# A change to a kernel

A Trainium2 kernel in Tile for eight cores. Each change is traced through the code before it is run; then its result is given, and at the end why.

## The inputs

From the reference program:

~~~python
D_MODEL = 1024
BATCH = 1
SEQ = 1024
DEPTH = 1
ATT_HEADS = 6
ATT_HEAD_DIM = 64
ATT_WIDTH = ATT_HEADS * ATT_HEAD_DIM
IDX_HEADS = 4
IDX_DIM = 64
TOPK_MAX = 256
QBLOCK = 32
POOL_GROUPS = 4
POOL_GROUP_DIM = 64
POOL_WIDTH = POOL_GROUPS * POOL_GROUP_DIM
POOL_WINDOWS = (2, 4, 8, 16)
GLA_HEADS = 4
GLA_DK = 48
GLA_DV = 96
GLA_KEY_WIDTH = GLA_HEADS * GLA_DK
GLA_VAL_WIDTH = GLA_HEADS * GLA_DV
GLA_GATE_RANK = 16
GLA_TAU = 16.0
GLA_CHUNK = 64
MIX_WIDTH = ATT_WIDTH + POOL_WIDTH + GLA_VAL_WIDTH
EPS = 1e-6
IN_SPLITS = (
    ATT_WIDTH, ATT_WIDTH, ATT_WIDTH, ATT_WIDTH,
    IDX_HEADS * IDX_DIM, IDX_DIM, IDX_HEADS,
    POOL_WIDTH, POOL_WIDTH,
    GLA_KEY_WIDTH, GLA_KEY_WIDTH, GLA_VAL_WIDTH,
    GLA_GATE_RANK, GLA_VAL_WIDTH,
)
IN_WIDTH = sum(IN_SPLITS)
kernel_name = "hybrid_dsa_pool_gla_parallel"
_drawn_inputs = setup_float32
def setup_float32(seed: int = 0) -> dict:
    key = jax.random.key(0)
    ks = jax.random.split(key, 12)
    f32 = jnp.float32
    x = jax.random.normal(ks[0], (BATCH, SEQ, D_MODEL), f32)
    norm_g = 1.0 + 0.05 * jax.random.normal(ks[1], (DEPTH, D_MODEL), f32)
    w_in = jax.random.normal(ks[2], (DEPTH, D_MODEL, IN_WIDTH), f32) * D_MODEL ** -0.5
    att_q_gain = 1.0 + 0.05 * jax.random.normal(ks[3], (DEPTH, ATT_HEAD_DIM), f32)
    att_k_gain = 1.0 + 0.05 * jax.random.normal(ks[4], (DEPTH, ATT_HEAD_DIM), f32)
    pool_w = jax.random.normal(ks[5], (DEPTH, POOL_GROUPS, POOL_GROUP_DIM, POOL_GROUP_DIM), f32) * POOL_GROUP_DIM ** -0.5
    pool_scale = 1.0 + 0.1 * jax.random.normal(ks[6], (DEPTH, POOL_WIDTH), f32)
    gla_w_gate = jax.random.normal(ks[7], (DEPTH, GLA_GATE_RANK, GLA_KEY_WIDTH), f32) * GLA_GATE_RANK ** -0.5
    gla_b_gate = 0.1 * jax.random.normal(ks[8], (DEPTH, GLA_KEY_WIDTH), f32)
    gla_out_gain = 1.0 + 0.05 * jax.random.normal(ks[9], (DEPTH, GLA_DV), f32)
    w_out = jax.random.normal(ks[10], (DEPTH, MIX_WIDTH, D_MODEL), f32) * MIX_WIDTH ** -0.5
    return {"x": x, "norm_g": norm_g, "w_in": w_in, "att_q_gain": att_q_gain,
            "att_k_gain": att_k_gain, "pool_w": pool_w, "pool_scale": pool_scale,
            "gla_w_gate": gla_w_gate, "gla_b_gate": gla_b_gate,
            "gla_out_gain": gla_out_gain, "w_out": w_out}
def setup_float32(seed=0):
    import zlib
    import numpy as np
    out = dict(_drawn_inputs(seed))
    spreads = {}
    factors = {'att_q_gain': 8.0,
     'att_k_gain': 8.0,
     'gla_b_gate': 3.658,
     'gla_out_gain': 3.138,
     'pool_scale': 3.318}
    for name, (base, spread) in spreads.items():
        noise = np.random.default_rng([zlib.crc32(name.encode()), seed]).standard_normal(out[name].shape)
        drawn = base * np.exp(spread * noise) if base else spread * noise
        out[name] = __import__('jax').numpy.asarray(drawn.astype(out[name].dtype))
    for name, factor in factors.items():
        out[name] = (out[name] * factor).astype(out[name].dtype)
    return out
def setup_inputs():
    return {k: jnp.asarray(v).astype(jnp.bfloat16) for k, v in setup_float32(0).items()}
~~~

## The kernel

This version passes the check below. Parts that the changes do not touch are left out, as marked.

~~~python
import numpy as np
import concourse.bass as bass
import concourse.tile as tile
from concourse import mybir, masks
from concourse.kernels.custom_comms.operand import DstId, remote_transfer
from concourse.libnrt import (
    TRN2_NUM_CORES_PER_NODE,
    PhysicalAddress,
    get_dma_mask_from_physical,
    logical_to_physical_core_id,
)
DBG = ()
BF = mybir.dt.bfloat16
F32 = mybir.dt.float32
ALU = mybir.AluOpType
ACT = mybir.ActivationFunctionType
AX = mybir.AxisListType
GROUPS = [list(range(8))]
NEG = -1.0e30
NBIS = 11
EPS = 1e-6
WINDOWS = (2, 4, 8, 16)
def input_shard_spec():
    return {"x": (None, ("core_a", "core_b", "hbm"), None)}
def _tables():
    import ml_dtypes
    bf = ml_dtypes.bfloat16
    p = np.arange(128)
    small = np.zeros((8, 128, 91), np.float32)
    band = np.zeros((8, 128, 8, 128), np.float32)
    for c in range(8):
        t = c * 128 + p
        small[c, :, 0] = t
        small[c, :, 1] = np.where(t < 256, -1e29, 3e38)
        below = 1.001 / np.sqrt(np.maximum(t - 254.0, 1.0))
        width = below + 1.001 / 16
        small[c, :, 74] = width / 2 - below
        small[c, :, 75:91] = width[:, None] * 2.0 ** -(np.arange(16) + 1.0)
        for cp in range(8):
            small[c, :, 2 + cp] = 0.0 if cp < c else NEG
            for j in range(8):
                small[c, :, 10 + cp * 8 + j] = 1.0 if cp < j < c else 0.0
        for g, w in enumerate(WINDOWS):
            for tt in range(128):
                cnt = min(c * 128 + tt + 1, w)
                for s in range(tt - w + 1, tt + 1):
                    if s >= 0:
                        band[c, s, g, tt] += 1.0 / cnt
                    elif c > 0:
                        band[c, 128 + s, 4 + g, tt] += 1.0 / cnt
                band[c, tt, g, tt] -= 1.0
    s = p[:, None]
    t = p[None, :]
    mats = np.zeros((128, 4, 128), np.float32)
    mats[:, 0] = ((s <= t).astype(np.float32) - (s <= 63)) / 16
    mats[:, 1] = (s <= t) / 16.0
    mats[:, 2] = -mats[:, 0]
    mats[:, 3] = (s > t) / 16.0
    tri = (s <= t).astype(np.float32)
    return small, band.astype(bf), mats, tri.astype(bf)
def _routes(node_id_4):
    phys = [logical_to_physical_core_id(lg, node_id_4, trn_type="TRN2") for lg in range(TRN2_NUM_CORES_PER_NODE)]
    res = {}
    for lg, ps in enumerate(phys):
        root = phys[lg - lg % 8]
        res[ps] = (lg % 8, root, get_dma_mask_from_physical(ps, root) & 0xFFFF)
    return res
def kernel(tc, ins, outs):
    nc = tc.nc
    V, S, G, T = nc.vector, nc.scalar, nc.gpsimd, nc.tensor
# ... lines 71 to 77 left out
    mats_d = nc.inline_tensor(mats_np, name="matstab")
    tri_d = nc.inline_tensor(tri_np, name="tritab")
    E = mybir.EngineType
    with tc.sbuf_pool(name="sb", bufs=1) as sb, tc.psum_pool(name="ps", bufs=1) as ps, \
            tc.manual_schedule(engines={E.PE, E.Activation, E.DVE, E.SP}):
        def t_(shape, dt, name):
            return sb.tile(shape, dt, name=name)
        def big(dt=F32, shape=(128, 1024)):
            return ps.tile(list(shape), dt, name="bigp", tag="bigp", bufs=3)
        def sml(shape, dt=F32):
            return ps.tile(list(shape), dt, name="smlp", tag="smlp", bufs=2)
        def dbg(name, ap, dt=None):
            if name in DBG:
                d = nc.dram_tensor("dbg_" + name, list(ap.shape), dt or F32)
                nc.sync.dma_start(out=d[:], in_=ap)
# ... lines 93 to 96 left out
        def wtile(n, name):
            return sb.tile([128, 8, n], BF, name=name, tag=name)
        def wload(w, o, c0, n):
            nc.sync.dma_start(out=w[:, :, o:o + n], in_=w_in[:, c0:c0 + n].rearrange("(k p) c -> p k c", p=128))
# ... lines 101 to 108 left out
        w_k = wtile(384, "w_k")
        wload(w_k, 0, 384, 384)
        spid = nc.sync.partition_id()
        small = t_([128, 91], F32, "small")
# ... lines 113 to 117 left out
        for half in range(2):
# ... lines 119 to 126 left out
        ident = t_([128, 128], BF, "ident")
# ... lines 128 to 130 left out
        iota = sb.tile([128, 1024], F32, name="iota", tag="iota")
# ... lines 132 to 134 left out
        half = t_([128, 1], F32, "half")
        V.memset(half[:], 0.5)
        mhalf = t_([128, 8], F32, "mhalf")
# ... lines 138 to 145 left out
        ggr = t_([128, 32], BF, "ggr")
# ... lines 147 to 151 left out
        A = t_([128, 4, 128], BF, "A")
        gst = t_([128, 326], F32, "gst")
        gcf = t_([128, 8], F32, "gcf")
        def warm_pe(n, o=None):
            o = big() if o is None else o
            for _ in range(n):
                T.matmul(o[:, 0:512], zeros[:, 0:128], zeros[:], start=True, stop=True)
        warm_pe(5)
        junk = sb.tile([128, 1024], BF, name="junk", tag="junk")
        ssq = t_([128, 1], F32, "ssq")
        rstd = t_([128, 1], F32, "rstd")
        hr = t_([128, 1], F32, "hr")
        rsc = t_([128, 1], F32, "rsc")
        r64 = t_([128, 1], F32, "r64")
        xh = t_([128, 8, 128], BF, "xh")
# ... lines 167 to 196 left out
        def pj(o, w, c0, n, xs, first, last):
            for k in range(8):
                T.matmul(o, xs[:, k, :], w[:, k, c0:c0 + n], start=(first and k == 0), stop=(last and k == 7))
        def proj(o, w, c0, n):
            pj(o, w, c0, n, xh, True, True)
        def gather(dst, src, pat, stream=None):
            with tc.collective(replica_groups=GROUPS, shared_outs=[dst], sems=1, stream=stream) as cc:
                (recv,) = cc.sems
                inc = cc.remote_dma_broadcast_einops(dst, src, remote_sem=recv, repeat=pat)
                cc.wait_inc(recv, inc, acquire=[dst])
        pik = big(shape=(128, 68))
        piq_ = big()
        ikr = t_([128, 128], BF, "ikr")
        ikT = t_([128, 128], BF, "ikT")
        iw = t_([128, 4], F32, "iw")
        gab = t_([128, 192], F32, "gab")
        gmn = t_([128, 192], F32, "gmn")
        ggT = t_([32, 128], BF, "ggT")
        pj(pik[:], w_idx, 256, 68, xh, True, False)
        pj(piq_[:, 0:256], w_idx, 0, 256, xh, True, False)
        pgg = sml([128, 16])
        proj(pgg[:], w_gg, 0, 16)
        S.activation(ggr[:, 0:16], pgg[:], ACT.Copy, scale=rstd[:])
        pj(pik[:], w_idx, 256, 68, xl, False, True)
        V.tensor_scalar(ikr[:, 0:64], pik[:, 0:64], rstd[:], None, ALU.mult)
        V.scalar_tensor_tensor(ikr[:, 64:128], pik[:, 0:64], rstd[:], ikr[:, 0:64], ALU.mult, ALU.subtract)
        S.copy(iw[:], pik[:, 64:68])
        tpg = sml([32, 128], BF)
        T.transpose(tpg[:], ggr[:], ident[:])
        S.copy(ggT[:], tpg[:])
        for k in range(4):
            T.matmul(piq_[:, 0:256], xl[:, k, :], w_idx[:, k, 0:256], start=False, stop=False)
        tpk = sml([128, 128], BF)
        T.transpose(tpk[:], ikr[:], ident[:])
        V.tensor_copy(ikT[:], tpk[:])
        for k in range(4, 8):
            T.matmul(piq_[:, 0:256], xl[:, k, :], w_idx[:, k, 0:256], start=False, stop=(k == 7))
        pgz = sml([128, 192])
        T.matmul(pgz[:], ggT[0:17, :], wg[:], start=True, stop=True)
        ikall = t_([128, 8, 128], BF, "ikall")
        with tc.high_priority():
            gather(ikall[:], ikT[:], "R p f -> S p R f")
        w_v = wtile(384, "w_v")
        V.tensor_copy(w_v[0:1, 0, 0:1], ikT[0:1, 0:1])
        wload(w_v, 0, 768, 384)
        w_gla = wtile(768, "w_gla")
        wload(w_gla, 0, 2372, 768)
        w_q = wtile(384, "w_q")
        wload(w_q, 0, 0, 384)
        mats = t_([128, 4, 128], F32, "mats")
        nc.sync.dma_start(out=mats[:], in_=mats_d[:])
        triones = t_([128, 1024], BF, "triones")
        G.memset(triones[:, 128:1024], 1.0)
        tri = triones[:, 0:128]
        nc.sync.dma_start(out=tri, in_=tri_d[:])
        w_puz = wtile(512, "w_puz")
        wload(w_puz, 0, 1860, 512)
# ... lines 254 to 256 left out
        for e in range(2):
            nc.sync.dma_start(out=pw[e * 64:e * 64 + 64, :, e * 64:e * 64 + 64],
                              in_=ins["pool_w"][0].rearrange("(j e) c d -> e c j d", e=2)[e])
        mixb = t_([128, 256], BF, "mixb")
        nc.sync.dma_start(out=mixb[:], in_=ins["pool_scale"][0].partition_broadcast(128))
        ogain = t_([128, 96], BF, "ogain")
        nc.sync.dma_start(out=ogain[:], in_=ins["gla_out_gain"][0].partition_broadcast(128))
        iqr = t_([128, 4, 2, 2, 64], BF, "iqr")
        piq = piq_[:, 0:256].rearrange("p (h d) -> p h d", h=4)
        for dup in range(2):
            S.copy(iqr[:, :, 0, dup, :], piq)
        for dup in range(2):
            V.tensor_sub(iqr[:, :, 1, dup, :], piq, iqr[:, :, 0, dup, :])
        S.activation(gab[:], pgz[:], ACT.Abs)
        S.copy(gmn[:], pgz[:])
        G.tensor_scalar(gmn[:], gmn[:], 0.0, None, ALU.min)
        S.activation(gab[:], gab[:], ACT.Exp, scale=-1.0)
        S.activation(gab[:], gab[:], ACT.Ln, bias=1.0)
        G.tensor_tensor(glog[:, :, 0:48], gmn[:].rearrange("p (h d) -> p h d", h=4), gab[:].rearrange("p (h d) -> p h d", h=4), ALU.subtract)
        iqT = t_([128, 8, 128], BF, "iqT")
        pkv = big()
        for k in range(4):
            T.matmul(pkv[:, 0:384], xh[:, k, :], w_k[:, k, :], start=(k == 0), stop=False)
        for q in range(2):
            tpq = sml([128, 4, 128], BF)
            for i in range(4):
                T.transpose(tpq[:, i, :], iqr[:, 2 * q + i // 2, i % 2, :, :].rearrange("p a d -> p (a d)"), ident[:])
            V.tensor_copy(iqT[:, q * 4:q * 4 + 4, :], tpq[:])
        for k in range(4, 8):
            T.matmul(pkv[:, 0:384], xh[:, k, :], w_k[:, k, :], start=False, stop=(k == 7))
        V.tensor_scalar(hr[:], rstd[:], 0.5, None, ALU.mult)
        V.tensor_scalar(rsc[:], rstd[:], 48 ** -0.5, None, ALU.mult)
        V.scalar_tensor_tensor(r64[:], rstd[:], 1.0 / 64, rstd[:], ALU.mult, ALU.mult)
        ksq = t_([128, 6, 64], F32, "ksq")
        S.activation(ksq[:].rearrange("p h d -> p (h d)"), pkv[:, 0:384], ACT.Square)
        cneg = sb.tile([128, 1024], F32, name="cneg", tag="cneg")
        V.tensor_scalar(cneg[:], iota[:], small[:, 0:1], NEG, ALU.is_gt, ALU.mult)
        qkg = t_([128, 1], F32, "qkg")
        V.scalar_tensor_tensor(qkg[:], qg[:], 0.125, kg[:], ALU.mult, ALU.mult)
        km = t_([128, 6], F32, "km")
        V.reduce_sum(km[:], ksq[:], axis=AX.X)
        V.tensor_scalar(km[:], km[:], r64[:], EPS, ALU.mult, ALU.add)
        with tc.high_priority():
            G.tensor_tensor(km[:], km[:], mhalf[:, 0:6], ALU.pow)
        kr = t_([128, 6, 64], BF, "kr")
        score = t_([128, 1024], F32, "score")
        ikflat = ikall[:].rearrange("p r f -> p (r f)")
        sps = {}
        def s_mm(h):
            sps[h] = sp = big()
            for c in range(2):
                for l in range(2):
                    T.matmul(sp[:, c * 512:(c + 1) * 512], iqT[:, 2 * h + l, :], ikflat[:, c * 512:(c + 1) * 512], start=(l == 0), stop=(l == 1))
        rls = {}
        def s_relu(h):
            rls[h] = sb.tile([128, 1024], F32, name="rl", tag="rl", bufs=3)
            S.activation(rls[h][:], sps[h][:], ACT.Relu)
        su = sb.tile([128, 1024], F32, name="su", tag="su")
        def s_acc(h):
            if h == 0:
                V.tensor_scalar(su[:], rls[h][:], iw[:, 0:1], None, ALU.mult)
            else:
                V.scalar_tensor_tensor(su[:], rls[h][:], iw[:, h:h + 1], su[:], ALU.mult, ALU.add)
        s_mm(0)
        s_mm(1)
        s_relu(0)
        s_relu(1)
        s_acc(0)
        s_mm(2)
        s_relu(2)
        s_acc(1)
        s_mm(3)
        s_relu(3)
        s_acc(2)
        for k in range(8):
            T.matmul(pkv[:, 512:896], xh[:, k, :], w_v[:, k, :], start=(k == 0), stop=(k == 7))
        S.activation(warm[:], ones_f[:], ACT.Exp)
        s_acc(3)
        ssc = t_([128, 1], F32, "ssc")
        S.activation(junk[:], su[:], ACT.Square, accum_out=ssc[:])
        sroot = t_([128, 1], F32, "sroot")
        with tc.high_priority():
            G.tensor_tensor(sroot[:], ssc[:], half[:], ALU.pow)
        V.tensor_add(score[:], su[:], cneg[:])
        V.tensor_scalar(km[:], km[:], rstd[:], None, ALU.mult)
        V.tensor_tensor(kr[:], pkv[:, 0:384].rearrange("p (h d) -> p h d", h=6), km[:].unsqueeze(2).to_broadcast([128, 6, 64]), ALU.mult)
        F = {}
        def p_k():
            F["tpk3"] = tpk3 = sml([128, 3, 128], BF)
            for j in range(3):
                T.transpose(tpk3[:, j, :], kr[:, 2 * j:2 * j + 2, :].rearrange("p h d -> p (h d)"), ident[:])
        def f_v():
            S.activation(vview[:, :, 0:64], pkv[:, 512:896].rearrange("p (h d) -> p h d", h=6), ACT.Copy, scale=rstd[:])
        def f_k():
            S.copy(kv[:, 0:384].rearrange("p (j f) -> p j f", j=3), F["tpk3"][:])
            with tc.high_priority():
                gather(KV[:], kv[:], "R p f -> S p R f", "kv")
        KV = t_([128, 8, 774], BF, "KV")
        zz = sb.tile([128, 1024], BF, name="zz", tag="bh", bufs=2)
        sgn = t_([128, 1], F32, "sgn")
        G.tensor_scalar(zz[:], score[:], 0.0, None, ALU.is_equal)
        KT = KV[:, :, 0:384]
        VA = KV[:, :, 384:774]
        dbg("score", score[:])
        gqk = t_([128, 2, 192], F32, "gqk")
        gv = t_([128, 4, 96], BF, "gv")
        def p_g():
            F["pg"] = pg = big()
            warm_pe(4, pg)
            proj(pg[:, 512:896], w_gla, 0, 384)
            proj(pg[:, 0:384], w_gla, 384, 384)
        def f_gq():
            S.activation(gqk[:, 0, :], F["pg"][:, 512:704], ACT.Copy, scale=rsc[:])
            S.activation(gqk[:, 1, :], F["pg"][:, 704:896], ACT.Copy, scale=rstd[:])
        def f_sign():
            S.activation(junk[:], score[:], ACT.Sign, accum_out=sgn[:])
            with tc.high_priority():
                G.tensor_scalar(qb[:], sgn[:], 2.0 ** -101, 256.0 * 2.0 ** -100, ALU.mult, ALU.add)
        def f_gv():
            S.activation(gv[:].rearrange("p h d -> p (h d)"), F["pg"][:, 0:384], ACT.Copy, scale=rstd[:])
        eb = t_([128, 4, 192], F32, "eb")
        def p_mats():
            F["pb"] = pb = big()
            for m in range(4):
                o0 = (m // 2) * 512 + (m % 2) * 192
                T.matmul(pb[:, o0:o0 + 192], mats[:, m, :], glog[:, :, 0:48], start=True, stop=True)
        def f_eb():
            S.activation(eb[:].rearrange("p (b m) f -> p b (m f)", b=2), F["pb"][:].rearrange("p (b f) -> p b f", b=2)[:, :, 0:384], ACT.Exp)
            with tc.high_priority():
                for m in (3, 2, 0, 1):
                    G.tensor_tensor(qk_t[:, m, :, 0:48], gqk[:, m // 2, :].rearrange("p (h d) -> p h d", h=4), eb[:, m, :].rearrange("p (h d) -> p h d", h=4), ALU.mult)
        def p_state():
            F["pS"] = pS = sml([128, 196])
            for h in range(4):
                j, e = h // 2, h % 2
                T.matmul(pS[e * 64:e * 64 + 64, j * 96:j * 96 + 96], qk_t[:, 3, h, :], gv[:, h, :], start=True, stop=True)
            for j in range(2):
                T.matmul(pS[:, 192 + j:193 + j], glog[:, 2 * j:2 * j + 2, :], ones_f[:], start=True, stop=True)
        def f_state():
            pS = F["pS"]
            S.copy(gst[:, 0:192], pS[:, 0:192])
            S.activation(gst[:, 192:194], pS[:, 192:194], ACT.Copy, scale=1.0 / 16)
        GS = t_([128, 8, 326], F32, "GS")
        def f_gsgather():
            with tc.high_priority():
                gather(GS[:], gst[:], "R p f -> S p R f", "gs")
        qkT = t_([128, 1, 2, 128], BF, "qkT")
        def p_qkt():
            F["tpt"] = tpt = sml([128, 6, 128], BF)
            for i in range(3):
                for j in range(2):
                    T.transpose(tpt[:, (4, 0, 2)[i] + j, :], qk_t[:, (2, 0, 1)[i], 2 * j:2 * j + 2, :].rearrange("p h d -> p (h d)"), ident[:])
        def f_qkt():
            tpt = F["tpt"]
            ktv = ktT[:].rearrange("p (j e) f -> p j e f", e=2)
            for e in range(2):
                S.copy(ktv[e * 64:e * 64 + 64, :, e, :], tpt[e * 64:e * 64 + 64, 4:6, :])
        def f_qkt2():
            S.copy(qkT[:, 0], F["tpt"][:, 0:2, :])
            qiv = qiT[:].rearrange("p (j e) f -> p j e f", e=2)
            for e in range(2):
                S.copy(qiv[e * 64:e * 64 + 64, :, e, :], F["tpt"][e * 64:e * 64 + 64, 2:4, :])
        def p_A():
            F["pA"] = pA = sml([128, 4, 128])
            for h in range(4):
                j, e = h // 2, h % 2
                T.matmul(pA[0:64, h, :], ktT[:, h, 0:64], qkT[:, 0, j, :], start=True, stop=True)
                T.matmul(pA[64:128, h, 64:128], ktT[:, h, 64:128], qkT[:, 0, j, 64:128], start=True, stop=True)
        As = sb.tile([128, 4, 128], BF, name="As", tag="junk")
        def f_As():
            S.copy(As[0:64, :, :], F["pA"][0:64, :, :])
            S.copy(As[64:128, :, 64:128], F["pA"][64:128, :, 64:128])
        def f_A():
            G.tensor_tensor(A[0:64, :, :], As[0:64, :, :], tri[0:64, :].unsqueeze(1).to_broadcast([64, 4, 128]), ALU.mult)
            G.tensor_tensor(A[64:128, :, 64:128], As[64:128, :, 64:128], tri[64:128, 64:128].unsqueeze(1).to_broadcast([64, 4, 64]), ALU.mult)
# ... lines 432 to 434 left out
        qr = t_([128, 6, 64], BF, "qr")
        def p_q():
            F["pqu"] = pqu = big()
            proj(pqu[:, 0:384], w_q, 0, 384)
        def p_pu():
            proj(F["pqu"][:, 512:768], w_puz, 0, 256)
        def f_q():
            S.copy(qs[:], F["pqu"][:, 0:384])
            with tc.high_priority():
                G.tensor_tensor(qsq[:].rearrange("p h d -> p (h d)"), qs[:], qs[:], ALU.mult)
        def f_q2():
            V.reduce_sum(qm[:], qsq[:], axis=AX.X)
            with tc.high_priority():
                G.tensor_scalar(qm[:], qm[:], r64[:], EPS, ALU.mult, ALU.add)
                G.tensor_tensor(qm[:], qm[:], mhalf[:, 0:6], ALU.pow)
                G.tensor_scalar(qm[:], qm[:], rstd[:], None, ALU.mult)
                G.tensor_tensor(qr[:], qs[:].rearrange("p (h d) -> p h d", h=6), qm[:].unsqueeze(2).to_broadcast([128, 6, 64]), ALU.mult)
        def p_qT():
            F["tpq3"] = tpq3 = sml([128, 3, 128], BF)
            for j in range(3):
                T.transpose(tpq3[:, j, :], qr[:, 2 * j:2 * j + 2, :].rearrange("p h d -> p (h d)"), ident[:])
        def f_qT():
            tpq3 = F["tpq3"]
            for e in range(2):
                S.activation(qT[e * 64:e * 64 + 64, :, e, :], tpq3[e * 64:e * 64 + 64, :, :], ACT.Copy, scale=qkg[e * 64:e * 64 + 64, :])
        pu = gst[:, 198:326].bitcast(BF)
        def f_pu():
            S.activation(pu, F["pqu"][:, 512:768], ACT.Copy, scale=rstd[:])
        th = sb.tile([128, 1024], F32, name="th", tag="cneg")
        gate = t_([128, 1024], BF, "gate")
        def p_pz():
            F["pgt"] = pgt = big()
            proj(pgt[:, 384:512], w_puz, 256, 128)
            proj(pgt[:, 512:640], w_puz, 384, 128)
        def p_az():
            proj(F["pgt"][:, 0:384], w_z, 0, 384)
        def p_gz():
            proj(F["pgt"][:, 640:1024], w_z, 384, 384)
        zc = sb.tile([128, 1024], F32, name="zc", tag="iota")
        gzo = t_([128, 4, 96], BF, "gzo")
        azg = t_([128, 384], BF, "azg")
        def f_tanh():
            S.activation(th[:], F["pgt"][:], ACT.Tanh, scale=hr[:])
            S.activation(zc[:], F["pgt"][:], ACT.Copy, scale=hr[:])
        def g_pz():
            G.tensor_tensor(th[:, 384:640], th[:, 384:640], zc[:, 384:640], ALU.mult)
            G.tensor_tensor(gate[:, 384:640], th[:, 384:640], zc[:, 384:640], ALU.add)
            G.tensor_tensor(y[:, 384:640], ysc[:, 0:256], gate[:, 384:640], ALU.mult)
        def g_az():
            G.tensor_tensor(th[:, 0:384], th[:, 0:384], zc[:, 0:384], ALU.mult)
            G.tensor_tensor(azg[:], th[:, 0:384], zc[:, 0:384], ALU.add)
        def g_gz():
            G.tensor_tensor(th[:, 640:1024], th[:, 640:1024], zc[:, 640:1024], ALU.mult)
            G.tensor_tensor(gate[:, 640:1024], th[:, 640:1024], zc[:, 640:1024], ALU.add)
            G.tensor_tensor(gzo[:], gate[:, 640:1024].rearrange("p (h d) -> p h d", h=4), ogain[:].unsqueeze(1).to_broadcast([128, 4, 96]), ALU.mult)
        pre = sb.tile([128, 1024], F32, name="pre", tag="rl", bufs=3)
        zT = sb.tile([128, 8, 128], BF, name="zT", tag="pT", bufs=2)
        qb = t_([128, 1], F32, "qb")
        quota = t_([128, 1], F32, "quota")
        score2 = sb.tile([128, 1024], F32, name="score2", tag="su")
        def p_zero():
            F["tpz"] = tpz = sml([128, 8, 128], BF)
            for r in range(8):
                T.transpose(tpz[:, r, :], zz[:, r * 128:(r + 1) * 128], ident[:])
        def f_zero():
            S.copy(zT[:], F["tpz"][:])
        def p_cnt():
            F["cnt"] = cnt = big()
            for r in range(8):
                for c0, c1 in ((r * 128, 512), (max(512, r * 128), 1024)):
                    if c0 < c1:
                        T.matmul(cnt[:, c0:c1], zT[:, r, :], triones[:, c0 - r * 128:c1 - r * 128], start=(r == 0), stop=(r == (3 if c1 == 512 else 7)))
        def f_mix():
            V.tensor_tensor(pw[:].rearrange("p j f -> p (j f)"), pw[:].rearrange("p j f -> p (j f)"), mixb[:], ALU.mult)
        def f_zero2():
            S.activation(quota[:], F["cnt"][:, 1023:1024], ACT.Identity, scale=-(2.0 ** -101), bias=qb[:])
            S.activation(pre[:], F["cnt"][:], ACT.Relu, scale=2.0 ** -100, bias=quota[:])
            with tc.high_priority():
                G.tensor_tensor(score2[:], score[:], pre[:], ALU.subtract)
        y = t_([128, 1024], BF, "y")
        yT = t_([128, 8, 128], BF, "yT")
        hsel = t_([128, 256], BF, "hsel")
# ... lines 517 to 526 left out
        def g_halo():
            G.tensor_copy(hsel[96:128, :], GS[96:128, bass.ds(prev, 1), 198:326].bitcast(BF).rearrange("p a f -> p (a f)"))
        def g_wl():
            for j in range(2):
                G.tensor_tensor(wx[:, j], small[:, 10:74].rearrange("p (a b) -> p b a", a=8),
                                GS[:, :, 192 + j:193 + j].to_broadcast([128, 8, 8]), ALU.mult)
            for n in (4, 2, 1):
                G.tensor_tensor(wx[:, :, 0:n], wx[:, :, 0:n], wx[:, :, n:2 * n], ALU.add)
            G.tensor_tensor(wl[:], wx[:, :, 0], small[:, 2:10].unsqueeze(1).to_broadcast([128, 2, 8]), ALU.add)
        def g_wlexp():
            S.activation(wl[:], wl[:], ACT.Exp)
        def g_carry():
            for j in range(2):
                G.tensor_tensor(gsc[:, :, j, :], GSv[:, 0:7, j, :], wl[:, j, 0:7].unsqueeze(2).to_broadcast([128, 7, 96]), ALU.mult)
        def g_pool():
            pp = sml([128, 2, 128])
            for j in range(2):
                for e in range(2):
                    g = 2 * j + e
                    o_ = pp[e * 64:e * 64 + 64, j, :]
                    T.matmul(o_, pu[:, g * 64:g * 64 + 64], band[:, g, :], start=True, stop=False)
                    T.matmul(o_, hsel[96:128, g * 64:g * 64 + 64], band[96:128, 4 + g, :], start=False, stop=True)
            S.copy(plT[:], pp[:])
        def g_pool2():
            pyb = sml([128, 256])
            for j in range(2):
                T.matmul(pyb[:, j * 128:(j + 1) * 128], plT[:, j, :], pw[:, j, :], start=True, stop=True)
            S.copy(ysc[:, 0:256], pyb[:])
        def g_O(hs):
            if hs[0] == 0:
                F["pO"] = sml([128, 4, 96])
            pO = F["pO"]
            for h in hs:
                j, e = h // 2, h % 2
                T.matmul(pO[:, h, :], A[:, h, :], gv[:, h, :], start=True, stop=False)
                for r in range(7):
                    T.matmul(pO[:, h, :], qiT[:, h, :], gsc[:, r, j, :], start=False, stop=(r == 6))
        def g_O2():
            for h in range(4):
                S.activation(osq[:, h, :], F["pO"][:, h, :], ACT.Square, accum_out=om[:, h:h + 1])
            G.tensor_scalar(om[:], om[:], 1.0 / 96, EPS, ALU.mult, ALU.add)
            G.tensor_tensor(om[:], om[:], mhalf[:, 0:4], ALU.pow)
        def g_O3():
            for h in range(4):
                V.scalar_tensor_tensor(y[:, 640 + h * 96:736 + h * 96], osc[:, h, :], om[:, h:h + 1], gzo[:, h, :], ALU.mult, ALU.mult)
        fill = [[p_k, f_v, p_q], [f_k, f_q, p_zero, p_mats], [f_zero, p_pu], [f_gq, f_gv, f_q2, p_cnt], [f_pu], [f_eb, p_state, p_pz],
                [f_zero2, f_mix, p_qkt, p_qT], [f_state, f_gsgather, p_az], [f_qkt], [f_qkt2, p_A, p_gz], []]
        f_sign()
        p_g()
        cj = sb.tile([128, 1024], BF, name="cj", tag="bh", bufs=2)
        cja = t_([128, 512], BF, "cja")
        steps = t_([128, 16], F32, "steps")
        tbs = t_([128, NBIS + 2], F32, "tbs")
        V.tensor_scalar(tbs[:, 0:1], small[:, 74:75], sroot[:], None, ALU.mult)
        V.tensor_scalar(steps[:], small[:, 75:91], sroot[:], None, ALU.mult)
        c1s = t_([128, NBIS], F32, "c1s")
        a2s = t_([128, NBIS], F32, "a2s")
        ind = t_([128, NBIS], F32, "ind")
        tms = t_([128, NBIS], F32, "tms")
        wo = t_([128, 8, 1024], BF, "wo")
        for i in range(NBIS):
            tb = tbs[:, i:i + 1]
            S.activation(cja[:], score[:, 512:1024], ACT.Sign, scale=-1.0, bias=tb, accum_out=a2s[:, i:i + 1])
            V.tensor_scalar(cj[:, 0:512], score[:, 0:512], tb, None, ALU.is_ge, ALU.add, accum_out=c1s[:, i:i + 1])
            V.tensor_sub(tms[:, i:i + 1], tb, steps[:, i + 1:i + 2])
            V.scalar_tensor_tensor(ind[:, i:i + 1], c1s[:, i:i + 1], 2.0, a2s[:, i:i + 1], ALU.mult, ALU.is_ge)
            V.scalar_tensor_tensor(tbs[:, i + 1:i + 2], ind[:, i:i + 1], steps[:, i:i + 1], tms[:, i:i + 1], ALU.mult, ALU.add)
            for f in fill[i]:
                f()
            if i == 9:
                V.tensor_copy(wo[0:1, 0, 0:1], steps[0:1, 0:1])
                for q in range(2):
                    nc.sync.dma_start(out=wo[:, q * 4:q * 4 + 4, :], in_=w_out[q * 512:q * 512 + 512, :].rearrange("(m p) n -> p m n", p=128))
        tbe = tbs[:, NBIS + 1:NBIS + 2]
        V.scalar_tensor_tensor(tbe, steps[:, NBIS:NBIS + 1], 1.25, tbs[:, NBIS:NBIS + 1], ALU.mult, ALU.add)
        tail = t_([128, 3], F32, "tail")
        f_qT()
        junk2 = sb.tile([128, 1024], BF, name="junk2", tag="bh", bufs=2)
        S.activation(junk2[:], score2[:], ACT.Sign, scale=-1.0, bias=tbe, accum_out=tail[:, 0:1])
        below = sb.tile([128, 1024], F32, name="below", tag="rl", bufs=3)
        V.tensor_scalar(below[:], score2[:], tbe, -3.0e30, ALU.is_ge, ALU.mult)
        V.tensor_add(below[:], below[:], score2[:])
        order = tc.manual_schedule(engines={E.Pool})
        order.__enter__()
        sel8 = t_([128, 8], F32, "sel8")
        G.tensor_scalar(tail[:, 1:2], tail[:, 0:1], 0.5, -257.5, ALU.mult, ALU.add)
        G.tensor_scalar(tail[:, 1:2], tail[:, 1:2], -0.5, 6.5, ALU.max, ALU.min)
        G.tensor_scalar(sel8[:], iota8[:], tail[:, 1:2], -1e38, ALU.is_lt, ALU.mult)
        mx8 = t_([128, 8], F32, "mx8")
        V.max(mx8[:], below[:])
        thr = t_([128, 1], F32, "thr")
        V.tensor_tensor_reduce(out=sel8[:], in0=sel8[:], in1=mx8[:], scale=1.0, scalar=-3.0e38, op0=ALU.add, op1=ALU.max, accum_out=thr[:])
        V.tensor_scalar(thr[:], thr[:], small[:, 1:2], -1e29, ALU.min, ALU.max)
        g_halo()
        g_wl()
# ... lines 622 to 632 left out
        def a_srow(h, w=0):
            j, e = h // 2, h % 2
            srows[h] = srow = big()
            warm_pe(w, srow)
            for c in range(2):
                T.matmul(srow[:, c * 512:(c + 1) * 512], qT[:, j, e, :], KT[:, c * 4:(c + 1) * 4, j * 128:(j + 1) * 128], start=True, stop=True)
        def a_max(h):
            sjs[h] = sj = sb.tile([128, 1024], F32, name="sj", tag="rl", bufs=3)
            V.tensor_tensor_reduce(out=sj[:], in0=srows[h][:], in1=mb[:], scale=-1.0, scalar=3.0e38, op0=ALU.add, op1=ALU.min, accum_out=nmx[:, h:h + 1])
        def a_exp(h):
            ps_[h] = p = sb.tile([128, 1024], BF, name="p", tag="bh", bufs=2)
            S.activation(p[:], sjs[h][:], ACT.Exp, scale=-1.0, bias=nmx[:, h:h + 1])
        def a_tp(h):
            tps[h] = tp = big(BF, (128, 16, 128))
            for r in range(8):
                T.transpose(tp[:, r if r < 5 else r + 3, :], ps_[h][:, r * 128:(r + 1) * 128], ident[:])
        def a_ev(h):
            pTs[h] = pT = sb.tile([128, 8, 128], BF, name="pT", tag="pT", bufs=2)
            V.tensor_copy(pT[:, 0:5, :], tps[h][:, 0:5, :])
            S.copy(pT[:, 5:8, :], tps[h][:, 8:11, :])
        def a_pv(h):
            if h % 2 == 0:
                pos[h // 2] = sml([128, 2, 65])
            for r in range(8):
                T.matmul(pos[h // 2][:, h % 2, :], pTs[h][:, r, :], VA[:, r, h * 65:(h + 1) * 65], start=(r == 0), stop=(r == 7))
        def a_y(j):
            po = pos[j]
            V.reciprocal(rs[:, 2 * j:2 * j + 2], po[:, :, 64])
            for e in range(2):
                h = 2 * j + e
                V.scalar_tensor_tensor(y[:, h * 64:(h + 1) * 64], po[:, e, 0:64], rs[:, h:h + 1], azg[:, h * 64:(h + 1) * 64], ALU.mult, ALU.mult)
        pout = {}
        def o_mm(c, m, last=False):
            T.matmul(pout[c][:], yT[:, m, :], wo[:, m, c * 512:(c + 1) * 512], start=False, stop=last)
        def o_res(c):
            pout[c] = big(shape=(128, 512))
            T.matmul(pout[c][:], ident[:], xrow[:, c * 512:(c + 1) * 512], start=True, stop=False)
# ... lines 670 to 746 left out
        every = sb.tile([128, 8, 1024], BF, name="every", tag="w_gla")
# ... lines 748 to 768 left out
~~~

## The check

Each version is built for the chip and then run in the instruction-level simulator with its race detector on. The run must end, and the outputs must be finite and agree with the reference within bounds. A version can fail by a data race, a semaphore race, a deadlock, NaN or inf, wrong values, a read of memory that it has not written, or a refusal by the build. The simulator fills memory that was never written with NaN and refuses most reads of bytes that still belong to an earlier tile. Tile gives a tile its slot at its first write; tiles of one tag take their slots in the order in which the code first writes them, while other ready work may be reordered; a deadlock over slots is found when the kernel is built.

## Change 1, to the kernel above

~~~diff
--- before.py
+++ after.py
@@ -33,9 +33,9 @@
         small[c, :, 0] = t
         small[c, :, 1] = np.where(t < 256, -1e29, 3e38)
         below = 1.001 / np.sqrt(np.maximum(t - 254.0, 1.0))
-        width = below + 1.001 / 16
-        small[c, :, 74] = width / 2 - below
-        small[c, :, 75:91] = width[:, None] * 2.0 ** -(np.arange(16) + 1.0)
+        small[c, :, 74] = 1.001 / 16 - below
+        small[c, :, 75] = below
+        small[c, :, 76:91] = 2.0 ** -np.arange(15.0)
         for cp in range(8):
             small[c, :, 2 + cp] = 0.0 if cp < c else NEG
             for j in range(8):
@@ -221,13 +221,13 @@
         V.tensor_scalar(ikr[:, 0:64], pik[:, 0:64], rstd[:], None, ALU.mult)
         V.scalar_tensor_tensor(ikr[:, 64:128], pik[:, 0:64], rstd[:], ikr[:, 0:64], ALU.mult, ALU.subtract)
         S.copy(iw[:], pik[:, 64:68])
-        tpg = sml([32, 128], BF)
-        T.transpose(tpg[:], ggr[:], ident[:])
-        S.copy(ggT[:], tpg[:])
         for k in range(4):
             T.matmul(piq_[:, 0:256], xl[:, k, :], w_idx[:, k, 0:256], start=False, stop=False)
         tpk = sml([128, 128], BF)
         T.transpose(tpk[:], ikr[:], ident[:])
+        tpg = sml([32, 128], BF)
+        T.transpose(tpg[:], ggr[:], ident[:])
+        S.copy(ggT[:], tpg[:])
         V.tensor_copy(ikT[:], tpk[:])
         for k in range(4, 8):
             T.matmul(piq_[:, 0:256], xl[:, k, :], w_idx[:, k, 0:256], start=False, stop=(k == 7))
@@ -239,12 +239,12 @@
         w_v = wtile(384, "w_v")
         V.tensor_copy(w_v[0:1, 0, 0:1], ikT[0:1, 0:1])
         wload(w_v, 0, 768, 384)
+        mats = t_([128, 4, 128], F32, "mats")
+        nc.sync.dma_start(out=mats[:], in_=mats_d[:])
         w_gla = wtile(768, "w_gla")
         wload(w_gla, 0, 2372, 768)
         w_q = wtile(384, "w_q")
         wload(w_q, 0, 0, 384)
-        mats = t_([128, 4, 128], F32, "mats")
-        nc.sync.dma_start(out=mats[:], in_=mats_d[:])
         triones = t_([128, 1024], BF, "triones")
         G.memset(triones[:, 128:1024], 1.0)
         tri = triones[:, 0:128]
@@ -263,10 +263,10 @@
         nc.sync.dma_start(out=ogain[:], in_=ins["gla_out_gain"][0].partition_broadcast(128))
         iqr = t_([128, 4, 2, 2, 64], BF, "iqr")
         piq = piq_[:, 0:256].rearrange("p (h d) -> p h d", h=4)
-        for dup in range(2):
-            S.copy(iqr[:, :, 0, dup, :], piq)
-        for dup in range(2):
-            V.tensor_sub(iqr[:, :, 1, dup, :], piq, iqr[:, :, 0, dup, :])
+        S.copy(iqr[:, :, 0, 0, :], piq)
+        V.tensor_sub(iqr[:, :, 1, 0, :], piq, iqr[:, :, 0, 0, :])
+        V.tensor_copy(iqr[:, :, 0, 1, :], iqr[:, :, 0, 0, :])
+        V.tensor_copy(iqr[:, :, 1, 1, :], iqr[:, :, 1, 0, :])
         S.activation(gab[:], pgz[:], ACT.Abs)
         S.copy(gmn[:], pgz[:])
         G.tensor_scalar(gmn[:], gmn[:], 0.0, None, ALU.min)
@@ -274,72 +274,67 @@
         S.activation(gab[:], gab[:], ACT.Ln, bias=1.0)
         G.tensor_tensor(glog[:, :, 0:48], gmn[:].rearrange("p (h d) -> p h d", h=4), gab[:].rearrange("p (h d) -> p h d", h=4), ALU.subtract)
         iqT = t_([128, 8, 128], BF, "iqT")
-        pkv = big()
+        pkk = big()
         for k in range(4):
-            T.matmul(pkv[:, 0:384], xh[:, k, :], w_k[:, k, :], start=(k == 0), stop=False)
+            T.matmul(pkk[:, 0:384], xh[:, k, :], w_k[:, k, :], start=(k == 0), stop=False)
         for q in range(2):
             tpq = sml([128, 4, 128], BF)
             for i in range(4):
                 T.transpose(tpq[:, i, :], iqr[:, 2 * q + i // 2, i % 2, :, :].rearrange("p a d -> p (a d)"), ident[:])
             V.tensor_copy(iqT[:, q * 4:q * 4 + 4, :], tpq[:])
-        for k in range(4, 8):
-            T.matmul(pkv[:, 0:384], xh[:, k, :], w_k[:, k, :], start=False, stop=(k == 7))
-        V.tensor_scalar(hr[:], rstd[:], 0.5, None, ALU.mult)
-        V.tensor_scalar(rsc[:], rstd[:], 48 ** -0.5, None, ALU.mult)
-        V.scalar_tensor_tensor(r64[:], rstd[:], 1.0 / 64, rstd[:], ALU.mult, ALU.mult)
-        ksq = t_([128, 6, 64], F32, "ksq")
-        S.activation(ksq[:].rearrange("p h d -> p (h d)"), pkv[:, 0:384], ACT.Square)
         cneg = sb.tile([128, 1024], F32, name="cneg", tag="cneg")
         V.tensor_scalar(cneg[:], iota[:], small[:, 0:1], NEG, ALU.is_gt, ALU.mult)
         qkg = t_([128, 1], F32, "qkg")
         V.scalar_tensor_tensor(qkg[:], qg[:], 0.125, kg[:], ALU.mult, ALU.mult)
-        km = t_([128, 6], F32, "km")
-        V.reduce_sum(km[:], ksq[:], axis=AX.X)
-        V.tensor_scalar(km[:], km[:], r64[:], EPS, ALU.mult, ALU.add)
-        with tc.high_priority():
-            G.tensor_tensor(km[:], km[:], mhalf[:, 0:6], ALU.pow)
         kr = t_([128, 6, 64], BF, "kr")
         score = t_([128, 1024], F32, "score")
         ikflat = ikall[:].rearrange("p r f -> p (r f)")
         sps = {}
+        def ps_half(shape):
+            return big()
         def s_mm(h):
-            sps[h] = sp = big()
             for c in range(2):
+                sps[h, c] = sp = (sml if (h, c) in ((0, 0), (0, 1), (2, 1), (3, 0)) else ps_half)([128, 512])
                 for l in range(2):
-                    T.matmul(sp[:, c * 512:(c + 1) * 512], iqT[:, 2 * h + l, :], ikflat[:, c * 512:(c + 1) * 512], start=(l == 0), stop=(l == 1))
+                    T.matmul(sp[:, 0:512], iqT[:, 2 * h + l, :], ikflat[:, c * 512:(c + 1) * 512], start=(l == 0), stop=(l == 1))
         rls = {}
+        V.tensor_scalar(hr[:], rstd[:], 0.5, None, ALU.mult)
+        V.tensor_scalar(rsc[:], rstd[:], 48 ** -0.5, None, ALU.mult)
+        V.scalar_tensor_tensor(r64[:], rstd[:], 1.0 / 64, rstd[:], ALU.mult, ALU.mult)
         def s_relu(h):
             rls[h] = sb.tile([128, 1024], F32, name="rl", tag="rl", bufs=3)
-            S.activation(rls[h][:], sps[h][:], ACT.Relu)
+            for c in range(2):
+                S.activation(rls[h][:, c * 512:c * 512 + 512], sps[h, c][:, 0:512], ACT.Relu)
         su = sb.tile([128, 1024], F32, name="su", tag="su")
         def s_acc(h):
-            if h == 0:
-                V.tensor_scalar(su[:], rls[h][:], iw[:, 0:1], None, ALU.mult)
-            else:
-                V.scalar_tensor_tensor(su[:], rls[h][:], iw[:, h:h + 1], su[:], ALU.mult, ALU.add)
-        s_mm(0)
-        s_mm(1)
-        s_relu(0)
-        s_relu(1)
-        s_acc(0)
-        s_mm(2)
-        s_relu(2)
-        s_acc(1)
-        s_mm(3)
-        s_relu(3)
-        s_acc(2)
+            for c in (slice(0, 512), slice(512, 1024)) if h < 3 else (slice(0, 1024),):
+                if h == 0:
+                    V.tensor_scalar(su[:, c], rls[h][:, c], iw[:, 0:1], None, ALU.mult)
+                else:
+                    V.scalar_tensor_tensor(su[:, c], rls[h][:, c], iw[:, h:h + 1], su[:, c], ALU.mult, ALU.add)
+        for h in range(4):
+            s_mm(h)
+            s_relu(h)
+            s_acc(h)
+        for k in range(4, 8):
+            T.matmul(pkk[:, 0:384], xh[:, k, :], w_k[:, k, :], start=False, stop=(k == 7))
+        pkv = big()
         for k in range(8):
             T.matmul(pkv[:, 512:896], xh[:, k, :], w_v[:, k, :], start=(k == 0), stop=(k == 7))
         S.activation(warm[:], ones_f[:], ACT.Exp)
-        s_acc(3)
+        ksq = t_([128, 6, 64], F32, "ksq")
+        S.activation(ksq[:].rearrange("p h d -> p (h d)"), pkk[:, 0:384], ACT.Square)
         ssc = t_([128, 1], F32, "ssc")
         S.activation(junk[:], su[:], ACT.Square, accum_out=ssc[:])
         sroot = t_([128, 1], F32, "sroot")
-        with tc.high_priority():
-            G.tensor_tensor(sroot[:], ssc[:], half[:], ALU.pow)
+        porder = tc.manual_schedule(engines={E.Pool})
+        porder.__enter__()
+        G.tensor_tensor(sroot[:], ssc[:], half[:], ALU.pow)
         V.tensor_add(score[:], su[:], cneg[:])
-        V.tensor_scalar(km[:], km[:], rstd[:], None, ALU.mult)
-        V.tensor_tensor(kr[:], pkv[:, 0:384].rearrange("p (h d) -> p h d", h=6), km[:].unsqueeze(2).to_broadcast([128, 6, 64]), ALU.mult)
+        km = t_([128, 6], F32, "km")
+        ks = t_([128, 384], F32, "ks")
+        zz = sb.tile([128, 1024], BF, name="zz", tag="bh", bufs=2)
+        G.tensor_scalar(zz[:], score[:], 0.0, None, ALU.is_equal)
         F = {}
         def p_k():
             F["tpk3"] = tpk3 = sml([128, 3, 128], BF)
@@ -352,9 +347,6 @@
             with tc.high_priority():
                 gather(KV[:], kv[:], "R p f -> S p R f", "kv")
         KV = t_([128, 8, 774], BF, "KV")
-        zz = sb.tile([128, 1024], BF, name="zz", tag="bh", bufs=2)
-        sgn = t_([128, 1], F32, "sgn")
-        G.tensor_scalar(zz[:], score[:], 0.0, None, ALU.is_equal)
         KT = KV[:, :, 0:384]
         VA = KV[:, :, 384:774]
         dbg("score", score[:])
@@ -362,16 +354,14 @@
         gv = t_([128, 4, 96], BF, "gv")
         def p_g():
             F["pg"] = pg = big()
-            warm_pe(4, pg)
             proj(pg[:, 512:896], w_gla, 0, 384)
             proj(pg[:, 0:384], w_gla, 384, 384)
-        def f_gq():
-            S.activation(gqk[:, 0, :], F["pg"][:, 512:704], ACT.Copy, scale=rsc[:])
-            S.activation(gqk[:, 1, :], F["pg"][:, 704:896], ACT.Copy, scale=rstd[:])
-        def f_sign():
-            S.activation(junk[:], score[:], ACT.Sign, accum_out=sgn[:])
-            with tc.high_priority():
-                G.tensor_scalar(qb[:], sgn[:], 2.0 ** -101, 256.0 * 2.0 ** -100, ALU.mult, ALU.add)
+        def f_gq(m):
+            S.activation(gqk[:, m, :], F["pg"][:, 512 + 192 * m:704 + 192 * m], ACT.Copy, scale=(rsc, rstd)[m][:])
+        def f_gq0():
+            f_gq(0)
+        def f_gq1():
+            f_gq(1)
         def f_gv():
             S.activation(gv[:].rearrange("p h d -> p (h d)"), F["pg"][:, 0:384], ACT.Copy, scale=rstd[:])
         eb = t_([128, 4, 192], F32, "eb")
@@ -382,6 +372,7 @@
                 T.matmul(pb[:, o0:o0 + 192], mats[:, m, :], glog[:, :, 0:48], start=True, stop=True)
         def f_eb():
             S.activation(eb[:].rearrange("p (b m) f -> p b (m f)", b=2), F["pb"][:].rearrange("p (b f) -> p b f", b=2)[:, :, 0:384], ACT.Exp)
+        def f_qk():
             with tc.high_priority():
                 for m in (3, 2, 0, 1):
                     G.tensor_tensor(qk_t[:, m, :, 0:48], gqk[:, m // 2, :].rearrange("p (h d) -> p h d", h=4), eb[:, m, :].rearrange("p (h d) -> p h d", h=4), ALU.mult)
@@ -489,7 +480,6 @@
             G.tensor_tensor(gzo[:], gate[:, 640:1024].rearrange("p (h d) -> p h d", h=4), ogain[:].unsqueeze(1).to_broadcast([128, 4, 96]), ALU.mult)
         pre = sb.tile([128, 1024], F32, name="pre", tag="rl", bufs=3)
         zT = sb.tile([128, 8, 128], BF, name="zT", tag="pT", bufs=2)
-        qb = t_([128, 1], F32, "qb")
         quota = t_([128, 1], F32, "quota")
         score2 = sb.tile([128, 1024], F32, name="score2", tag="su")
         def p_zero():
@@ -497,7 +487,9 @@
             for r in range(8):
                 T.transpose(tpz[:, r, :], zz[:, r * 128:(r + 1) * 128], ident[:])
         def f_zero():
-            S.copy(zT[:], F["tpz"][:])
+            S.copy(zT[:, 0:4, :], F["tpz"][:, 0:4, :])
+        def f_zero1():
+            S.copy(zT[:, 4:8, :], F["tpz"][:, 4:8, :])
         def p_cnt():
             F["cnt"] = cnt = big()
             for r in range(8):
@@ -506,11 +498,13 @@
                         T.matmul(cnt[:, c0:c1], zT[:, r, :], triones[:, c0 - r * 128:c1 - r * 128], start=(r == 0), stop=(r == (3 if c1 == 512 else 7)))
         def f_mix():
             V.tensor_tensor(pw[:].rearrange("p j f -> p (j f)"), pw[:].rearrange("p j f -> p (j f)"), mixb[:], ALU.mult)
-        def f_zero2():
-            S.activation(quota[:], F["cnt"][:, 1023:1024], ACT.Identity, scale=-(2.0 ** -101), bias=qb[:])
-            S.activation(pre[:], F["cnt"][:], ACT.Relu, scale=2.0 ** -100, bias=quota[:])
+        def f_zero2(c=0):
+            o = slice(c * 512, c * 512 + 512)
+            S.activation(pre[:, o], F["cnt"][:, o], ACT.Relu, scale=2.0 ** -100, bias=quota[:])
             with tc.high_priority():
-                G.tensor_tensor(score2[:], score[:], pre[:], ALU.subtract)
+                G.tensor_tensor(score2[:, o], score[:, o], pre[:, o], ALU.subtract)
+        def f_zero3():
+            f_zero2(1)
         y = t_([128, 1024], BF, "y")
         yT = t_([128, 8, 128], BF, "yT")
         hsel = t_([128, 256], BF, "hsel")
@@ -569,28 +563,44 @@
         def g_O3():
             for h in range(4):
                 V.scalar_tensor_tensor(y[:, 640 + h * 96:736 + h * 96], osc[:, h, :], om[:, h:h + 1], gzo[:, h, :], ALU.mult, ALU.mult)
-        fill = [[p_k, f_v, p_q], [f_k, f_q, p_zero, p_mats], [f_zero, p_pu], [f_gq, f_gv, f_q2, p_cnt], [f_pu], [f_eb, p_state, p_pz],
-                [f_zero2, f_mix, p_qkt, p_qT], [f_state, f_gsgather, p_az], [f_qkt], [f_qkt2, p_A, p_gz], []]
-        f_sign()
+        fill = [[p_zero], [f_v, p_q], [f_eb, p_k], [f_gq1, f_zero], [f_zero1, f_q, p_cnt], [f_gq0, f_qk, f_gv, p_pu, p_state], [f_k, f_q2, f_state, f_mix, p_pz],
+                [f_pu, f_gsgather, p_qkt, p_az], [f_zero2, p_qT], [f_zero3, p_gz], [f_qkt]]
+        p_mats()
         p_g()
         cj = sb.tile([128, 1024], BF, name="cj", tag="bh", bufs=2)
         cja = t_([128, 512], BF, "cja")
         steps = t_([128, 16], F32, "steps")
         tbs = t_([128, NBIS + 2], F32, "tbs")
-        V.tensor_scalar(tbs[:, 0:1], small[:, 74:75], sroot[:], None, ALU.mult)
-        V.tensor_scalar(steps[:], small[:, 75:91], sroot[:], None, ALU.mult)
+        wsel = t_([128, 1], F32, "wsel")
+        tiny = t_([128, 1], F32, "tiny")
+        V.memset(tiny[:], 1e-37)
         c1s = t_([128, NBIS], F32, "c1s")
         a2s = t_([128, NBIS], F32, "a2s")
         ind = t_([128, NBIS], F32, "ind")
         tms = t_([128, NBIS], F32, "tms")
         wo = t_([128, 8, 1024], BF, "wo")
         for i in range(NBIS):
-            tb = tbs[:, i:i + 1]
+            tb = tbs[:, i:i + 1] if i else tiny[:]
             S.activation(cja[:], score[:, 512:1024], ACT.Sign, scale=-1.0, bias=tb, accum_out=a2s[:, i:i + 1])
             V.tensor_scalar(cj[:, 0:512], score[:, 0:512], tb, None, ALU.is_ge, ALU.add, accum_out=c1s[:, i:i + 1])
-            V.tensor_sub(tms[:, i:i + 1], tb, steps[:, i + 1:i + 2])
+            if i:
+                V.tensor_sub(tms[:, i:i + 1], tb, steps[:, i + 1:i + 2])
             V.scalar_tensor_tensor(ind[:, i:i + 1], c1s[:, i:i + 1], 2.0, a2s[:, i:i + 1], ALU.mult, ALU.is_ge)
-            V.scalar_tensor_tensor(tbs[:, i + 1:i + 2], ind[:, i:i + 1], steps[:, i:i + 1], tms[:, i:i + 1], ALU.mult, ALU.add)
+            if i:
+                V.scalar_tensor_tensor(tbs[:, i + 1:i + 2], ind[:, i:i + 1], steps[:, i:i + 1], tms[:, i:i + 1], ALU.mult, ALU.add)
+            else:
+                V.tensor_scalar(wsel[:], ind[:, 0:1], small[:, 74:75], small[:, 75:76], ALU.mult, ALU.add)
+                V.tensor_scalar(steps[:, 0:15], small[:, 76:91], wsel[:], sroot[:], ALU.mult, ALU.mult)
+                V.scalar_tensor_tensor(tbs[:, 1:2], ind[:, 0:1], 0.5, steps[:, 0:1], ALU.subtract, ALU.mult)
+                V.reduce_sum(km[:], ksq[:], axis=AX.X)
+                S.copy(ks[:], pkk[:, 0:384])
+                G.tensor_scalar(km[:], km[:], r64[:], EPS, ALU.mult, ALU.add)
+                G.tensor_tensor(km[:], km[:], mhalf[:, 0:6], ALU.pow)
+                G.tensor_scalar(km[:], km[:], rstd[:], None, ALU.mult)
+                G.tensor_tensor(kr[:], ks[:].rearrange("p (h d) -> p h d", h=6), km[:].unsqueeze(2).to_broadcast([128, 6, 64]), ALU.mult)
+                G.tensor_scalar(quota[:], a2s[:, 0:1], -0.5, c1s[:, 0:1], ALU.mult, ALU.add)
+                G.tensor_scalar(quota[:], quota[:], 2.0 ** -100, None, ALU.mult)
+                porder.__exit__(None, None, None)
             for f in fill[i]:
                 f()
             if i == 9:
@@ -600,6 +610,8 @@
         tbe = tbs[:, NBIS + 1:NBIS + 2]
         V.scalar_tensor_tensor(tbe, steps[:, NBIS:NBIS + 1], 1.25, tbs[:, NBIS:NBIS + 1], ALU.mult, ALU.add)
         tail = t_([128, 3], F32, "tail")
+        f_qkt2()
+        p_A()
         f_qT()
         junk2 = sb.tile([128, 1024], BF, name="junk2", tag="bh", bufs=2)
         S.activation(junk2[:], score2[:], ACT.Sign, scale=-1.0, bias=tbe, accum_out=tail[:, 0:1])
~~~

### Trace

1. The diff, in order.
- `_tables`: columns 74..90 of `small` are redefined; the width stays 91.
- `tpg` moves after `tpk` (tag smlp).
- The `mats` DMA moves ahead of `w_gla`.
- `iqr`: duplicates become SBUF copies.
- `pkv` splits into `pkk` (K) and a later `pkv` (V), both bigp.
- Scores go per 512 columns: heads (0,0), (0,1), (2,1), (3,0) in smlp, the rest in bigp.
- `hr`, `rsc`, `r64`, `ksq` and `km` move.
- `porder` fixes Pool order from `sroot` to `quota`; `ks`, `wsel` and `tiny` are new.
- `warm_pe(4, pg)`, `f_sign`, `sgn` and `qb` go.
- `f_gq`, `f_eb`, `f_zero` and `f_zero2` are split; `fill` is reordered; `f_qkt2` and `p_A` move after the loop.
- Bisection trip 0 tests `tiny`.

2. Table. `2.0 ** -np.arange(15.0)` has 15 values for columns 76:91. Column 74 is 1.001/16 − below and column 75 is below. All three are used only by the new lines.

3. Is the bisection the same search? At trip 0, `c1s` counts first-half scores ≥ 1e-37, and `a2s` is second-half below minus above. `ind` = (2·c1 ≥ a2s) means P ≥ 256, P being the positives. `wsel` is then 1.001/16 or below, and `steps[j]` = w·2^-j. `tbs[1]` = (ind − 0.5)·w, the middle of [0, w] or [−w, 0]. Trip 1: `tms` = tb − w/4, then + ind·w/2, giving ±w/4. Trip 5 moves by ±steps[6]. Trip 10 reads `steps[11]`, and `tbe` reads `steps[11]` and `tbs[11]`. Columns 0..14 of `steps` are written; column 15, `tbs[0]` and `tms[0]` are not read in the printed lines.

4. Is the last interval too coarse for the eight-value tail? For t = 1023, below is 0.036. The old last step was 0.0985/4096 = 2.4e-5; the new one is 3.05e-5 or 1.8e-5 of sroot. With 1024 scores of rms about 1/32, the 2.25 steps hold about one score. For t = 300 with `ind` 0 it is 7.2e-5, under one score. With P < 256 and zeros filling the quota, the top of the range is 0 and `tbe` = +0.25 step; zeros stay below it, and rank clamp 6.5 lands on a kept zero. The values hold.

5. Does the new `quota` equal the old one? Old, times 2^100: −Z/2 + (P − N)/2 + 256 = P − 256. New: c1 − a2s/2 = c1 + above2 − 256 = P − 256. A zero score gives sign(1e-37) = +1, and 1e-37 is a normal fp32. Equal.

6. bigp has three slots of two banks, smlp two of one bank: all 8 banks, as before. Trace bigp:
- `pik`, `piq_`, `pkk` fill the three. (1,0) and (1,1) take the slots of `pik` and `piq_`, last read by the `iw`/`ikr` and `iqr` lines. (2,0) and (3,1) follow `s_relu(1)`.
- `pkv` takes (2,0)'s slot after `s_relu(2)`; `pb` takes (3,1)'s after `s_relu(3)`.
- `pg` finds `pkk`, `pkv` and `pb` live. Can it deadlock? PE stalls at `p_g` until `S.copy(ks[:], pkk[:, 0:384])`. Ahead of that copy, ScalarE has the Exp, two Squares and Sign of trip 0, none of them needing `pg`; `pkk`'s k = 4..7 are already ahead on PE. It closes.
- `pqu` follows `f_v` (trip 1), `cnt` follows `f_eb` (trip 2), `pgt` in trip 6 follows `f_gv` (trip 5). No cycle.

7. Trace smlp. `tpk` and `tpg` sit together; `pgz` needs one back, from `ikT` or `ggT` copies, both issued earlier. (0,0) and (0,1) follow the `tpq` copies and the `pgz` reads. (2,1) and (3,0) follow `s_relu(0)`. `tpz` (trip 0) is freed by `f_zero1` in trip 4, `tpk3` (trip 2) by `f_k` in trip 6. `pS` in trip 5 gets `tpz`'s slot. `tpt` (trip 7) and `tpq3` (trip 8) take the two freed in trip 6. `pA` after the loop needs `tpt` gone: `f_qkt2` stands just before it, and `f_qT` then frees `tpq3`. Had `p_A` stayed in trip 9 it would have met both slots held. As placed, it closes.

8. Does splitting the K accumulation lose sums? `pkk` starts only at k = 0, and its bank sees no other start until k = 7. The Trainium skill's PSUM page limits the clearing by a first matmul to its own bank, and the transposes and score matmuls lie in other tiles' banks.

9. Who writes before who reads?
- `pg` columns 384:512 and 896:1024 are now unwritten; `f_gq` reads 512:896 and `f_gv` 0:384.
- `pkv` has only 512:896 written; `f_v` reads just that.
- Each score half is read as `[:, 0:512]`, fully written.
- `gqk[:, 0]` (trip 5), `gqk[:, 1]` (trip 3) and `eb` (trip 2) precede `f_qk`.
- `f_state` (6) and `f_pu` (7) precede `f_gsgather`; `f_v` (1) and `f_k` (6) precede the kv gather.
- Both `score2` halves (8, 9) precede `junk2`.

10. Can `porder` block? Pool runs sroot, zz, km three times, kr, quota twice. They wait on `ssc`, `score`, `ksq`, `ks`, `a2s` and `c1s`, none needing `pg`. The region exits before `fill[0]`, inside the outer region. `glog` is traced earlier and needs only ScalarE's Ln, which precedes the relus. No cycle closes.

11. Operands. Pool reads `ks`, not `pkk`, so the skill's rule that GpSimd cannot touch PSUM is kept. The two pointer scalars in the `wsel` and `steps` lines are both fp32, so they have the same dtype, as its VectorE page requires. The `iqr` copies stay in SBUF; `V.tensor_sub` on `piq` needs `S.copy`'s output, so the two engines take that bank in turn. SBUF growth is about 1.5 KiB for `ks`; the total cannot be formed from the printed lines.

12. Tags. `score2` reuses `su` after the Square and `tensor_add`. `pre` takes an rl slot after `s_acc`. `zz` and `cj` hold the two bh slots, and `junk2` follows `p_zero`. `As` in "junk" follows the Square. Callers of `f_As` are left out, but `p_A` precedes those lines.

13. No fault is found. The riskiest access is `pg`'s first write while all three bigp slots are held; the trip-0 `S.copy(ks[:], pkk[:, 0:384])` releases one independently. What remains is unseen space and lines left out. The forecast is a pass.

Verdict before the run: it passes the check (chance of passing: 85 in 100).

### Result

The version passed the check.

## Why change 1 passed

A near version read memory that it had not written, or went out of bounds:

~~~text
concourse.bass_interp.WorkerFailure: Worker process crashed during simulation: 1 (exit code 1), 2 (exit code 1), 3 (exit code 1), 4 (exit code 1), 5 (exit code 1), 6 (exit code 1), 8 (exit code 1)
Worker 1 raised RuntimeError: Attempt to read data for sbuf tensor ks_415 (id: 75) accessed memory that's uninitialized
(The other workers' errors are in this exception's `raised`, and on stderr.)
~~~

From that version to this one:

~~~diff
--- before.py
+++ after.py
@@ -240,10 +240,10 @@
         V.tensor_copy(w_v[0:1, 0, 0:1], ikT[0:1, 0:1])
         wload(w_v, 0, 768, 384)
+        mats = t_([128, 4, 128], F32, "mats")
+        nc.sync.dma_start(out=mats[:], in_=mats_d[:])
         w_gla = wtile(768, "w_gla")
         wload(w_gla, 0, 2372, 768)
         w_q = wtile(384, "w_q")
         wload(w_q, 0, 0, 384)
-        mats = t_([128, 4, 128], F32, "mats")
-        nc.sync.dma_start(out=mats[:], in_=mats_d[:])
         triones = t_([128, 1024], BF, "triones")
         G.memset(triones[:, 128:1024], 1.0)
@@ -357,6 +357,4 @@
             proj(pg[:, 512:896], w_gla, 0, 384)
             proj(pg[:, 0:384], w_gla, 384, 384)
-        def f_ks():
-            S.copy(ks[:], pkk[:, 0:384])
         def f_gq(m):
             S.activation(gqk[:, m, :], F["pg"][:, 512 + 192 * m:704 + 192 * m], ACT.Copy, scale=(rsc, rstd)[m][:])
@@ -566,5 +564,5 @@
             for h in range(4):
                 V.scalar_tensor_tensor(y[:, 640 + h * 96:736 + h * 96], osc[:, h, :], om[:, h:h + 1], gzo[:, h, :], ALU.mult, ALU.mult)
-        fill = [[f_ks, p_zero], [f_v, p_q], [f_eb, p_k], [f_gq1, f_zero], [f_zero1, f_q, p_cnt], [f_gq0, f_qk, f_gv, p_pu, p_state], [f_k, f_q2, f_state, f_mix, p_pz],
+        fill = [[p_zero], [f_v, p_q], [f_eb, p_k], [f_gq1, f_zero], [f_zero1, f_q, p_cnt], [f_gq0, f_qk, f_gv, p_pu, p_state], [f_k, f_q2, f_state, f_mix, p_pz],
                 [f_pu, f_gsgather, p_qkt, p_az], [f_zero2, p_qT], [f_zero3, p_gz], [f_qkt]]
         p_mats()
@@ -596,4 +594,5 @@
                 V.scalar_tensor_tensor(tbs[:, 1:2], ind[:, 0:1], 0.5, steps[:, 0:1], ALU.subtract, ALU.mult)
                 V.reduce_sum(km[:], ksq[:], axis=AX.X)
+                S.copy(ks[:], pkk[:, 0:384])
                 G.tensor_scalar(km[:], km[:], r64[:], EPS, ALU.mult, ALU.add)
                 G.tensor_tensor(km[:], km[:], mhalf[:, 0:6], ALU.pow)
~~~

The place where this could most easily have broken is the new SBUF copy of K that Pool reads. `kr` is now built by `G.tensor_tensor(kr[:], ks[:]...)`, and `ks` has one printed writer, `S.copy(ks[:], pkk[:, 0:384])`. In the passing version that copy is written in the trip-0 `else` branch, after `V.reduce_sum(km[:], ksq[:], axis=AX.X)` and ahead of the Pool line that reads `ks`. Tile therefore records a true dependency, ScalarE write before Pool read.

In the near version the copy sat in `f_ks`, called from `fill[0]`. The line `for f in fill[i]: f()` comes after the `else` branch, so the read of `ks` was traced before any write. A dependency is drawn from accesses already recorded, so the read waited for no writer, and the later copy could only be ordered behind it. The message names that tensor: `ks_415` "accessed memory that's uninitialized". The deciding rule comes from the code order and the message: the simulator refuses most reads of SBUF bytes never written, this Pool read of `ks` among them.

The other difference, the earlier `mats` DMA, stands before `p_mats` in both versions and does not bear on `ks`.

The copy is also the last read of `pkk`, so it releases the one `bigp` slot that `p_g` needs; `pkv` and `pb` hold the other two.

On a chip. No chip run of this version is shown, and a pass in the simulator leaves that open.

The trace in hindsight. The forecast was right. The deciding facts are in steps 6 and 10: step 6 quotes the `ks` copy and puts it behind the Sign of trip 0, and step 10 lists `ks` among what Pool waits on, in a region that exits before `fill[0]`. Step 9, the write-before-read list, leaves `ks` out, though the near version failed there; step 13 names the first write of `pg` as the riskiest access and cites the copy only for the slot it releases, not for the read of `ks`.

Step 7 is right that `tpt` and `tpq3` take the two slots freed in trip 6: `f_k` frees `tpk3` and `f_state` frees `pS` there. Its "Had `p_A` stayed in trip 9 it would have met both slots held" follows from the code but was not run.

Three details are off without changing the forecast. In step 4 the old width at t = 1023 is 0.0987, not 0.0985; the step of 2.4e-5 stands. In step 9 columns 896:1024 of `pg` are not newly unwritten: the removed `warm_pe(4, pg)` wrote only `o[:, 0:512]`. In step 10 `glog` needs `gmn`, after Pool's own min, as well as the Ln.

Step 12 leans on left-out callers of `f_As`. The result settles step 13's doubt about unseen space.

To carry over. When an instruction that read PSUM is moved to Pool and given a new SBUF copy to read, check that the copy's line is executed by the Python code before the reading line, following deferred functions such as those in `fill` to the point where they are called.
